# A change to a kernel

A Trainium2 kernel in raw Bass. Each change is traced through the code before it is run; then its result is given, and at the end why.

## The inputs

From the reference program:

~~~python
D_MODEL = 1024
BATCH = 1
SEQ = 256
DEPTH = 2
CTX_LEN = 256
GRID_W = 64
N_MIXERS = 4
ALPHA = (2 * DEPTH) ** 0.25
BETA = (8 * DEPTH) ** -0.25
LN_EPS = 1e-5
ATT_HEADS = 8
ATT_HEAD_DIM = D_MODEL // (2 * ATT_HEADS)
ROPE_THETA = 10000.0
Q_BLOCK = 128
POOL_WINDOWS = (2, 4, 8, 16)
POOL_GROUP = D_MODEL // len(POOL_WINDOWS)
FFT_GROUPS = 4
FFT_GROUP = D_MODEL // FFT_GROUPS
HY_BANDS = 16
HY_EMB = 2 * HY_BANDS + 1
HY_FILTER_HIDDEN = 64
HY_TARGET = 1e-2
HY_FAST = 0.3
HY_SLOW = 1.5
N_EXPERTS = 16
N_GROUPS = 4
EXPERTS_PER_GROUP = N_EXPERTS // N_GROUPS
TOP_K = 2
D_EXPERT = 1024
MOE_BLOCK = 256
kernel_name = "hybrid_diffusion_interleaved_moe_trunk"
_drawn_inputs = setup_inputs
def setup_inputs(seed: int = 0) -> dict:
    key = jax.random.key(seed)
    ks = list(jax.random.split(key, 40))
    f32 = jnp.float32
    def nrm(i, shape, s):
        return jax.random.normal(ks[i], shape, f32) * s
    nA, nB, nC, nD = n_layers_of(0), n_layers_of(1), n_layers_of(2), n_layers_of(3)
    D = D_MODEL
    return {
        "x": nrm(0, (BATCH, SEQ, D), 1.0),
        "c": nrm(1, (BATCH, D), 1.0),
        "ctx": nrm(2, (BATCH, CTX_LEN, D), 1.0),
        "c_ctx": nrm(3, (D,), 1.0),
        "mod_w": nrm(4, (DEPTH, D, 6 * D), 0.3 * D ** -0.5),
        "mod_b": nrm(5, (DEPTH, 6 * D), 0.02),
        "ln_g": 1.0 + nrm(6, (DEPTH, 2, D), 0.02),
        "ln_b": nrm(7, (DEPTH, 2, D), 0.02),
        "attn_wqkv": nrm(8, (nA, D, 3 * D), D ** -0.5),
        "attn_wo": nrm(9, (nA, D, D), BETA * D ** -0.5),
        "attn_lam": nrm(10, (nA, 4, ATT_HEAD_DIM), 0.1),
        "attn_subln": 1.0 + nrm(11, (nA, 2 * ATT_HEAD_DIM), 0.02),
        "pool_w": nrm(12, (nB, len(POOL_WINDOWS), POOL_GROUP, POOL_GROUP), BETA * POOL_GROUP ** -0.5),
        "pool_scale": 1.0 + nrm(13, (nB, D), 0.02),
        "fnet_w": nrm(14, (nC, D, D), BETA * D ** -0.5),
        "fnet_b": nrm(15, (nC, D), 0.02),
        "hy_win": nrm(16, (nD, D, 3 * D), D ** -0.5),
        "hy_bin": nrm(17, (nD, 3 * D), 0.02),
        "hy_conv_w": nrm(18, (nD, 3, 3 * D), 3 ** -0.5),
        "hy_conv_b": nrm(19, (nD, 3 * D), 0.02),
        "hy_f1": nrm(20, (nD, HY_EMB, HY_FILTER_HIDDEN), HY_EMB ** -0.5),
        "hy_fb1": nrm(21, (nD, HY_FILTER_HIDDEN), 0.02),
        "hy_f2": nrm(22, (nD, HY_FILTER_HIDDEN, HY_FILTER_HIDDEN), HY_FILTER_HIDDEN ** -0.5),
        "hy_fb2": nrm(23, (nD, HY_FILTER_HIDDEN), 0.02),
        "hy_f3": nrm(24, (nD, HY_FILTER_HIDDEN, 2 * D), 0.02),
        "hy_freq": 1.0 + nrm(25, (nD, HY_FILTER_HIDDEN), 0.02),
        "hy_skip": nrm(26, (nD, D), 0.1),
        "hy_wo": nrm(27, (nD, D, D), BETA * D ** -0.5),
        "hy_bo": nrm(28, (nD, D), 0.02),
        "router_w": nrm(29, (D, N_EXPERTS), D ** -0.5),
        "router_b": nrm(30, (N_EXPERTS,), 0.01),
        "moe_wg": nrm(31, (DEPTH, N_EXPERTS, D, D_EXPERT), D ** -0.5),
        "moe_wu": nrm(32, (DEPTH, N_EXPERTS, D, D_EXPERT), D ** -0.5),
        "moe_wd": nrm(33, (DEPTH, N_EXPERTS, D_EXPERT, D), BETA * D_EXPERT ** -0.5),
    }
def setup_inputs(seed=0):
    import zlib
    import numpy as np
    out = dict(_drawn_inputs(seed))
    spreads = {}
    factors = {}
    for name, (base, spread) in spreads.items():
        noise = np.random.default_rng([zlib.crc32(name.encode()), seed]).standard_normal(out[name].shape)
        drawn = base * np.exp(spread * noise) if base else spread * noise
        out[name] = __import__('jax').numpy.asarray(drawn.astype(out[name].dtype))
    for name, factor in factors.items():
        out[name] = (out[name] * factor).astype(out[name].dtype)
    return out
~~~

## The kernel

This version passes the check below. Parts that the changes do not touch are left out, as marked.

~~~python
import math
from contextlib import ExitStack
import concourse.bass as bass
from concourse import mybir
F32 = mybir.dt.float32
I32 = mybir.dt.int32
ALU = mybir.AluOpType
ACT = mybir.ActivationFunctionType
AX = mybir.AxisListType.X
P = 128
D = 1024
KT = D // P
TOK = 256
TT = TOK // P
NB = 512
HALF = D // 2
HEADS, HD = 8, 64
HPJ = 4
KEYS = 2 * TOK
KEYT = KEYS // P
NE, NG, EG = 16, 4, 4
SLOTS = 64
DEPTH = 2
ALPHA = (2 * DEPTH) ** 0.25
EPS = 1e-5
LAM_INIT = 0.8 - 0.6 * math.exp(-0.3 * 0)
SCALE = HD ** -0.5
NMOD = 6 * D // NB
SH1, SC1, G1, SH2, SC2, G2 = range(6)
RING = 10
SHIFT = 2
UNIT = 4096
EU = 6
BAND = P + 8
PHASE_A = ([("mod", m) for m in (0, 2, 1, 3)]
           + [(k, j) for j in range(2) for k in ("k", "q", "v")] + [("wo", 0), ("wo", 1)])
A_POS = {u: n for n, u in enumerate(PHASE_A)}
NA = len(PHASE_A)
EARLY = {("mod", 0): (2, 1), ("mod", 2): (3, 1), ("k", 0): (0, 1), ("mod", 1): (1, 1), ("mod", 3): (6, 1),
         ("q", 0): (1, 2), ("v", 0): (0, 2), ("k", 1): (1, 3), ("q", 1): (0, 3), ("v", 1): (1, 4), ("wo", 0): (0, 4),
         ("wo", 1): (1, 5)}
FREED_BY = {("q", 0): ("mod", 1), ("v", 0): ("k", 0), ("k", 1): ("q", 0), ("q", 1): ("v", 0), ("v", 1): ("k", 1),
            ("wo", 0): ("q", 1), ("wo", 1): ("v", 1)}
SUMS = [(0, m) for m in range(4, NMOD)] + [(1, m) for m in range(NMOD)]
SUMS0 = NMOD - 4
NSUM = len(SUMS)
SUM_BUFS = 8
BATCH = 4
POOL_UNIT = NE * EU
LAYER_BASE = [0, POOL_UNIT + 1]
PAIRS = NE // 2
GROUPS = [(kind, j, t) for j in range(2) for kind, n in (("k", 4), ("q", 2), ("v", 4)) for t in range(n)]
# ... lines 53 to 57 left out
QK = [g for g, (kind, _, _) in enumerate(GROUPS) if kind != "v"]
QK_N = {g: n for n, g in enumerate(QK)}
STEPS = [(j, t, h) for j in range(2) for t in range(TT) for h in range(HPJ)]
NS = len(STEPS)
FILL = {s: [] for s in range(NS + 3)}
for _s in range(10):
    FILL[_s].append(("g", 10 + _s))
BATCH_AT = {6: 0, 10: 1, 14: 2, 18: 3, 21: 4}
JOBS = ("cols_0", "g1_0", "g1_1", "cols_1", "gt_0", "joint_0", "joint_1", "rpart", "gt_1")
JOB_AT = {10: (0,), 11: (1,), 12: (2,), 13: (3, 4), 14: (5, 6), 15: (7, 8)}
JOB_BANK = (6, 6, 6, 7, 6, 6, 7, 6, 7)
C_ID, C_TRI, C_ONE, C_IOTA = (P * i for i in range(4))
C_TWO = 4 * P
C_ROW = C_TWO + 2
C_PICK = C_ROW + 63
C_PLUS = C_PICK + NMOD + 16
C_LT = C_PLUS + 1
C_SUM = C_LT + EG * EG
C_EPS = C_SUM + NE
C_FLAT = C_EPS + 1
C_END = C_FLAT + 1
def row_at(m):
    return 32 * (m % 4) + m // 4
# ... lines 81 to 117 left out
def trunk(nc, x, c, ctx, c_ctx, mod_w, mod_b, ln_g, ln_b, attn_wqkv, attn_wo, attn_lam, attn_subln,
          pool_w, pool_scale, router_w, router_b, moe_wg, moe_wu, moe_wd, consts, rope, band, out):
    with ExitStack() as st:
        def sb(name, n, dt=F32, p=P):
            return st.enter_context(nc.sbuf_tensor(name, [p, n], dt))
        sems = {}
        def sem(name):
            if name not in sems:
                sems[name] = st.enter_context(nc.semaphore(name))
            return sems[name]
        ring = sb("ring", RING * UNIT)
        xn = sb("xn", TT * D)
        tra = sb("tra", 2 * D)
        work = sb("work", 2 * D)
        extra = sb("extra", D)
        cst = sb("cst", C_END)
        rows = [sb(f"rows{i}", NB) for i in range(DEPTH)]
        modp = sb("modp", 2 * NB)
        gt0 = sb("gt0", NB)
        rwa = [sb(f"rwa{i}", KT * 32) for i in range(2)]
        rb = sb("rb", NE)
        cols = sb("cols", 472 + 32 + 2)
        stat = sb("stat", 24)
        mv = sb("mv", 6 * TT)
        small = sb("small", 6 * 2 * NE)
        nchunk = sb("nchunk", 1, I32)
        ps = st.enter_context(nc.psum_tensor("ps", [P, 8, NB], F32))
        ident = cst[:, C_ID:C_ID + P]
        joint = modp
        gt = [gt0[:, :], rows[1][:, :]]
        pscale = gt0[:, :]
        rw = rwa[1]
        both = cols[:, 0:224].rearrange("p (s q m) -> p s q m", s=2, q=4)
        mcol = [both[:, :, :, 0:NMOD], cols[:, 224:320].rearrange("p (s q m) -> p s q m", s=2, q=4)]
        ncol = both[:, :, :, NMOD:]
        hcol = cols[:, 472:504].rearrange("p (w h q c) -> p w h q c", w=2, h=2, q=4)
        pcol = cols[:, 504:506]
        acol = [cols[:, 320 + 16 * n:336 + 16 * n].rearrange("p (s q h) -> p s q h", s=2, q=4) for n in range(3)]
        bcol = [cols[:, 368 + 16 * n:384 + 16 * n].rearrange("p (s q h) -> p s q h", s=2, q=4) for n in range(3)]
        xcol = cols[:, 416:464].rearrange("p (b n q h) -> p b n q h", b=2, n=3, q=4)
        flat = cols[:, 464:472]
        def one(a, k, s=0):
            return a[:, s, k % 4, k // 4:k // 4 + 1]
        def xone(b, n, k):
            return xcol[:, b, n, k % 4, k // 4:k // 4 + 1]
        def slot(s):
            return ring[:, s * UNIT:(s + 1) * UNIT]
        hT = ring[:, 4 * UNIT:5 * UNIT].rearrange("p (k t) -> p k t", k=KT)
        kT = ring[:, 5 * UNIT:6 * UNIT].rearrange("p (h t) -> p h t", h=HEADS)
        vv = ring[:, 6 * UNIT:7 * UNIT].rearrange("p (t n) -> p t n", t=KEYT)
        e8, e9 = 8 * UNIT, 9 * UNIT
        qT = [a.rearrange("p (h t) -> p h t", h=HPJ) for a in (ring[:, 7 * UNIT:7 * UNIT + 1024], ring[:, e9:e9 + D])]
        osb = ring[:, 7 * UNIT + 2048:8 * UNIT].rearrange("p (t n) -> p t n", t=TT)
        cin = ring[:, 7 * UNIT + 2048:8 * UNIT].rearrange("p (t n) -> p t n", t=TT)
        sums = ([modp[:, i * NB:(i + 1) * NB] for i in range(2)] + [extra[:, i * NB:(i + 1) * NB] for i in range(2)]
                + [ring[:, e8 + 2 * D + i * NB:e8 + 2 * D + (i + 1) * NB] for i in range(4)])
        nat = [ring[:, e8 + i * NB:e8 + i * NB + NB] for i in range(2)]
        rtmp = [ring[:, e8 + i * NB:e8 + i * NB + NB] for i in (2, 3)]
        gate1 = ring[:, e9 + D:e9 + 2 * D]
        small9 = ring[:, e9 + 2 * D:e9 + 3 * D]
        ybuf = ring[:, e9 + 3 * D:e9 + 4 * D]
        zbuf = [ring[:, e9:e9 + D], small9]
        pr = [work[:, b * 2 * NB:(b + 1) * 2 * NB].rearrange("p (n k) -> p n k", n=2) for b in range(2)]
        att = [tra[:, b * NB:(b + 1) * NB] for b in range(2)]
        aT = [tra[:, (2 + b) * NB:(3 + b) * NB] for b in range(2)]
        oT = [a.rearrange("p (k t) -> p k t", k=KT) for a in (ring[:, e8:e8 + D], tra[:, 0:D])]
        ropes = small9[:, 0:256].rearrange("p (t c n) -> p t c n", t=TT, c=2)
        lamb = small9[:, 256:512]
        ltmp = small9[:, 512:640]
        cs = small9[:, 768:1024]
        mx = small[:, 0:4].rearrange("p (b n) -> p b n", b=2)
        nb = small[:, 4:8].rearrange("p (b n) -> p b n", b=2)
        sm = small[:, 8:12].rearrange("p (b n) -> p b n", b=2)
        rs = small[:, 12:16].rearrange("p (b n) -> p b n", b=2)
        rl = small[:, 16:18]
        ss = small[:, 32:48].rearrange("p (t h) -> p t h", t=TT)
        lam = small[:, 48:56]
        ors = small[:, 64:80].rearrange("p (t h) -> p t h", t=TT)
        subln = small9[:, 640:768]
        crow, csig = work[0:2 * KT, 0:P], work[0:2 * KT, P:2 * P]
        nT = tra[:, :].rearrange("p (k t) -> p k t", k=KT)
        poolT = tra[:, :].rearrange("p (k t) -> p k t", k=KT)
        xT8 = work[:, :].rearrange("p (k t) -> p k t", k=KT)
        xg = [tra[:, b * D:(b + 1) * D].rearrange("p (k s) -> p k s", k=KT) for b in range(2)]
        hmid = work[:, 0:NB]
        hTt = work[:, NB:2 * NB].rearrange("p (j s) -> p j s", j=4)
        ysb = work[:, 2 * NB:3 * NB]
        sig = work[:, 3 * NB:4 * NB]
        sgat = extra[:, 0:TT * P].rearrange("p (t s) -> p t s", t=TT)
        ssc = extra[:, TT * P:2 * TT * P].rearrange("p (t s) -> p t s", t=TT)
        swT = [extra[:, NB + 256 * b:NB + 256 * b + 256] for b in range(2)]
        lparts = extra[:, NB:NB + TOK]
        pair = extra[:, NB + TOK:NB + 2 * TOK]
        pair_a = pair[:, 0:TT * NG * EG * EG]
        pair_b = pair[:, TT * NG * EG * EG:]
        prob = small[:, 0:32].rearrange("p (t e) -> p t e", t=TT)
        sel = small[:, 32:64].rearrange("p (t e) -> p t e", t=TT)
        wgt = small[:, 64:96].rearrange("p (t e) -> p t e", t=TT)
        rt = small[:, 128:160].rearrange("p (t e) -> p t e", t=TT)
        gs = small[:, 160:168].rearrange("p (t g) -> p t g", t=TT)
        gt2 = small[:, 168:176].rearrange("p (t g) -> p t g", t=TT)
        col = small[:, 176:186]
        def ring_slot(v):
            return (v + SHIFT) % RING, v // RING + 1
        def landed(eng, v):
            s, n = ring_slot(v)
            eng.wait_ge(sem(f"ring_loaded_{s}"), 16 * n)
        def used(eng, v):
            eng.wait_ge(sem("unit_used"), NA + v + 1)
        def early_used(eng, unit):
            eng.wait_ge(sem("unit_used"), A_POS[unit] + 1)
        def score_bank(s):
            return 0 if s in (10, 12, 14) else 2
        def group_done(eng, g):
            kind, j, t = GROUPS[g]
            if t == (1 if kind == "q" else 3):
                early_used(eng, (kind, j))
            else:
                eng.wait_ge(sem("qkv_done"), sum(1 for k2, _, t2 in GROUPS[:g + 1] if t2 != (1 if k2 == "q" else 3)))
        def mixed(eng, t, h):
            if t == 0:
                eng.wait_ge(sem("mix_done"), 2)
            else:
                early_used(eng, ("wo", h))
        def normed(eng, n, t, h=None):
            if t == 0 or h == 0:
                eng.wait_ge(sem("norm_act"), 3 * n + (3 if t else 1 if h == 0 else 2))
            else:
                if h is None:
                    eng.wait_ge(sem("norm_act"), 3 * n + 3)
                eng.wait_ge(sem("norm_dve"), n + 1)
        def in_order(n, to, src):
            if n == 1:
                return to, src
            return to.rearrange("p (k f) -> p f k", k=4), src.rearrange("p (f k) -> p f k", k=4)
        def first_unit(layer, e):
            return LAYER_BASE[layer] + e * EU
        def further(eng, layer, chunk, body, first=None, end=None):
            eng.wait_ge(sem("routed"), layer + 1)
            chunks = eng.value_load(nchunk[0:1, 0:1], min_val=0, max_val=TOK // SLOTS - 1)
            with eng.If(chunks > 0):
                if first is not None:
                    first()
                with eng.Fori(0, chunks) as ci:
                    if chunk is not None:
                        chunk(ci)
                    with eng.Fori(0, NE) as e:
                        body(ci * NE + e, e)
                if end is not None:
                    end()
        def columns(w, n):
            return w[:, n * NB:(n + 1) * NB].rearrange("(k p) n -> p k n", p=P)
        def acc_bank(g):
            return g if g < 4 else g % 2
        block = st.enter_context(nc.Block())
        @block.sync
        def _(sp):
            def load(dst, src, s):
                sp.dma_start(dst, src).then_inc(s, 16)
            load(crow[0:KT], c.rearrange("a (k p) -> (a k) p", p=P), sem("c_loaded"))
            load(crow[KT:2 * KT], c_ctx.rearrange("(k p) -> k p", p=P), sem("c_loaded"))
            load(cst[:, :], consts, sem("consts_loaded"))
            def load_early(unit):
                kind, i = unit
                if unit in FREED_BY:
                    early_used(sp, FREED_BY[unit])
                w, n = {"mod": (mod_w[0], i), "q": (attn_wqkv[0], i), "k": (attn_wqkv[0], 2 + i),
                        "v": (attn_wqkv[0], 4 + i), "wo": (attn_wo[0], i)}[kind]
                s, _ = EARLY[unit]
                load(slot(s).rearrange("p (k n) -> p k n", k=KT), columns(w, n), sem(f"early_loaded_{s}"))
            load(xn[:, :].rearrange("p (t n) -> p t n", t=TT), x[0].rearrange("(t p) n -> p t n", p=P), sem("x_loaded"))
            for unit in EARLY:
                load_early(unit)
                if unit == ("mod", 2):
                    load(cin, ctx[0].rearrange("(t p) n -> p t n", p=P), sem("ctx_loaded"))
            def slot_free(v):
                if v < 2:
                    sp.wait_ge(sem("summed"), NSUM - 1 + v)
                elif v == 2:
                    early_used(sp, ("v", 1))
                elif v == 3:
                    sp.wait_ge(sem("scores_done"), NS)
                elif v == 4:
                    sp.wait_ge(sem("pv_done"), NS)
                elif v == 5:
                    sp.wait_ge(sem("oT_done"), 2 * TT)
                elif v == 6:
                    sp.wait_ge(sem("mix_done"), 2)
                elif v == 7:
                    normed(sp, 0, 1)
                elif v < RING:
                    sp.wait_ge(sem("unit_used"), NA - RING + v + 1)
                else:
                    used(sp, v - RING)
            def load_expert(layer, e):
                for n in range(EU):
                    v = first_unit(layer, e) + n
                    slot_free(v)
                    s, _ = ring_slot(v)
                    src = (moe_wg, moe_wu, moe_wd)[n // 2][layer, e, (n % 2) * HALF:(n % 2 + 1) * HALF, :]
                    load(slot(s).rearrange("p (k n) -> p k n", k=4), src.rearrange("(p k) n -> p k n", p=P),
                         sem(f"ring_loaded_{s}"))
            def further_loads(layer):
                def body(n, e):
                    used(sp, first_unit(layer, NE) - 1)
                    sp.wait_ge(sem(f"x{layer}_down"), n + 1)
                    for u in range(EU):
                        w = (moe_wg, moe_wu, moe_wd)[u // 2][layer]
                        src = w[bass.ds(e, 1), (u % 2) * HALF:(u % 2 + 1) * HALF, :].rearrange("e (p k) n -> p (e k) n", p=P)
                        load(slot(u).rearrange("p (k n) -> p k n", k=4), src, sem(f"x{layer}_loaded"))
                further(sp, layer, None, body, end=lambda: sp.wait_ge(sem("further_done"), layer + 1))
            for layer in range(DEPTH):
                for e in range(NE):
                    load_expert(layer, e)
                further_loads(layer)
                if layer == 0:
                    slot_free(POOL_UNIT)
                    s, _ = ring_slot(POOL_UNIT)
                    load(slot(s)[:, 0:2048].rearrange("p (k n) -> p k n", k=KT),
                         pool_w[0].rearrange("g (k p) n -> p (g k) n", p=P), sem("pool_loaded"))
                    load(slot(s)[:, 2048:2048 + TT * 4 * BAND], band, sem(f"ring_loaded_{s}"))
            for t in range(TT):
                for h in range(2):
                    sp.wait_ge(sem("out_ready"), 2 * t + h + 1)
                    load(out[0, t * P:(t + 1) * P, h * NB:(h + 1) * NB], xn[:, t * D + h * NB:t * D + (h + 1) * NB],
                         sem("stored"))
            sp.wait_ge(sem("stored"), 16 * 2 * TT)
        @block.gpsimd
        def _(pool):
            for n, (layer, m) in enumerate(SUMS):
                s = 2 + n % 2
                if n < 2:
                    pool.wait_ge(sem("unit_used"), s - 1)
                    pool.wait_ge(sem("early_loaded_6"), 16)
                else:
                    pool.wait_ge(sem("summed"), n - 1)
                pool.dma_start(slot(s).rearrange("p (k n) -> p k n", k=KT), columns(mod_w[layer], m))\
                    .then_inc(sem(f"sum_loaded_{n % 2}"), 16)
            pool.wait_ge(sem("job_out"), len(JOBS))
            pool.wait_ge(sem("pool_loaded"), 16)
            pw = slot(ring_slot(POOL_UNIT)[0])[:, 0:2048].rearrange("p (g k n) -> p g k n", g=4, k=2)
            for g in range(4):
                gate = joint[:, g * TOK:(g + 1) * TOK].unsqueeze(1).to_broadcast([P, 2, TOK])
                nc.gpsimd.tensor_tensor(pw[:, g], pw[:, g], gate, ALU.mult).then_inc(sem("pool_gated"), 1)
        @block.tensor
        def _(pe):
            mm = nc.tensor.matmul
            def bank(b, p0=0, p1=P, n0=0, n1=NB):
                return ps[p0:p1, b, n0:n1]
            def turn_blocks(b, src, n=4):
                for k in range(n):
                    last = nc.tensor.transpose(bank(b, 0, P, k * P, k * P + P), src[:, k * P:k * P + P], ident)
                return last
            def early(unit):
                s, n = EARLY[unit]
                pe.wait_ge(sem(f"early_loaded_{s}"), 16 * n)
                return slot(s).rearrange("p (k n) -> p k n", k=KT)
            def pick(row, m=P):
                return cst[:, C_ID + row:C_ID + row + 1].to_broadcast([P, m])
            pe.wait_ge(sem("consts_loaded"), 16)
            pe.wait_ge(sem("crow_ready"), 1)
            nc.tensor.transpose(bank(7, 0, P, 0, 2 * KT), crow, cst[0:2 * KT, C_ID:C_ID + 2 * KT])\
                .then_inc(sem("ccol_done"), 1)
            def turn_tokens(i):
                src = xn[:, i * D:(i + 1) * D] if i < TT else cin[:, i - TT, :]
                for b in range(2):
                    part = 2 * i + b
                    if part == 3:
                        pe.wait_ge(sem("cs_ready"), 2)
                    if part >= 4:
                        pe.wait_ge(sem("hT_copied"), part - 3)
                    turn_blocks(4 + part % 4, src[:, b * NB:(b + 1) * NB]).then_inc(sem("hT_done"), 1)
            def mod_parts(i):
                w = early(PHASE_A[i])
                for r in range(2):
                    for g in range(4):
                        k = 4 * r + g
                        last = mm(bank((0, 1, 4, 5)[i], 32 * g, 32 * g + 32), cs[:, 32 * k:32 * k + 32], w[:, k, :],
                                  start=(r == 0), stop=(r == 1), skip_group_check=True)
                last.then_inc(sem("unit_used"), 1)
            def mod_columns(i):
                m, bk = PHASE_A[i][1], (2, 3, 6, 7)[i]
                pe.wait_ge(sem("modp_copied"), i + 1)
                for q in range(4):
                    mm(bank(bk, 0, P, 2 * q, 2 * q + 2), sums[i % 2][:, q * P:q * P + P], cst[:, C_TWO:C_TWO + 2],
                       start=True, stop=False, skip_group_check=True)
                    last = mm(bank(bk, 0, P, 2 * q, 2 * q + 2), rows[0][:, q * P:q * P + P], pick(row_at(m), 2),
                              start=False, stop=True, skip_group_check=True)
                last.then_inc(sem("hcols_done"), 1)
            def row_batch(b):
                pe.wait_ge(sem("summed"), BATCH * b + BATCH)
                if b == SUMS0 // BATCH:
                    pe.wait_ge(sem("rows_ready"), 1)
                for g in range(4):
                    n = BATCH * b + g
                    j = SUMS[n][1] // 4
                    last = mm(bank(7, 32 * g, 32 * g + 32), cst[:, C_ROW + 31 - j:C_ROW + 63 - j], sums[n % SUM_BUFS],
                              start=n < 4 or SUMS0 <= n < SUMS0 + 4, stop=True, skip_group_check=True)
                last.then_inc(sem("row_done"), 1)
            pe.wait_ge(sem("x_loaded"), 16)
            for i in range(TT):
                turn_tokens(i)
            pe.wait_ge(sem("rows_loaded_0"), 6 * 16)
            for i in range(2):
                mod_parts(i)
                mod_columns(i)
            pe.wait_ge(sem("ctx_loaded"), 16)
            for i in range(TT, KEYT):
                turn_tokens(i)
            def out_of_psum(g):
                e, n = EVAC[g]
                pe.wait_ge(sem(f"qkv_out_{e}"), n + 1)
            def finish(g, ins):
                kind, _, t = GROUPS[g]
                ins.then_inc(sem("unit_used" if t == (1 if kind == "q" else 3) else "qkv_done"), 1)
            def half_group(g, part):
                kind, j, t = GROUPS[g]
                w = early((kind, j))
                pe.wait_ge(sem("lat_ready" if t < TT else "ctx_ready"), 4 * part + 4)
                for k in range(4 * part, 4 * part + 4):
                    last = mm(bank(acc_bank(g)), hT[:, k, t * P:t * P + P], w[:, k, :], start=(k == 0), stop=(k == KT - 1))
                if part == 1:
                    finish(g, last)
            def group(g):
                kind, j, t = GROUPS[g]
                w = early((kind, j))
                out_of_psum(g - 4 if g < 6 else g - 2)
                for k in range(KT):
                    last = mm(bank(acc_bank(g)), hT[:, k, t * P:t * P + P], w[:, k, :], start=(k == 0), stop=(k == KT - 1))
                finish(g, last)
            def turn(g):
                if g in QK_N:
                    n = QK_N[g]
                    out_of_psum(g)
                    if n:
                        pe.wait_ge(sem("qkT_copied"), n)
                    turn_blocks(6, nat[n % 2]).then_inc(sem("qkT_done"), 1)
            half_group(0, 0)
            half_group(1, 0)
            pe.wait_ge(sem("hT_copied"), 2 * KEYT)
            mod_parts(2)
            half_group(2, 0)
            mod_columns(2)
            mod_parts(3)
            half_group(3, 0)
            mod_columns(3)
            for g in range(10):
                if g < 4:
                    half_group(g, 1)
                else:
                    group(g)
                if g:
                    turn(g - 1)
                if g in BATCH_AT:
                    row_batch(BATCH_AT[g])
            def scores(s):
                j, t, h = STEPS[s]
                pe.wait_ge(sem("qkT_copied"), 6 * (j + 1))
                if s == 10:
                    out_of_psum(18)
                    out_of_psum(19)
                elif s:
                    pe.wait_ge(sem("exp_done"), 2 * (s if s < 10 else s - 1))
                for n in range(2):
                    rows_n = slice(HD * n, HD * n + HD)
                    last = mm(bank(score_bank(s) + n), qT[j][rows_n, h, t * P:t * P + P],
                              kT[rows_n, HPJ * j + h, :], start=True, stop=True)
                last.then_inc(sem("scores_done"), 1)
            def turn_probs(s):
                pe.wait_ge(sem("att_ready"), s + 1)
                if s:
                    pe.wait_ge(sem("aT_copied"), s)
                turn_blocks(4, att[s % 2]).then_inc(sem("aT_done"), 1)
            def values(s):
                j, t, h = STEPS[s]
                hh = HPJ * j + h
                pe.wait_ge(sem("aT_copied"), s + 1)
                out_of_psum(9 if j == 0 else 19)
                if s:
                    pe.wait_ge(sem("o_copied"), s)
                for k in range(KEYT):
                    last = mm(bank(5, 0, P, 0, P), aT[s % 2][:, k * P:k * P + P], vv[:, k, hh * P:hh * P + P],
                              start=(k == 0), stop=(k == KEYT - 1))
                last.then_inc(sem("pv_done"), 1)
            prev = 9
            def turn_heads(t):
                pe.wait_ge(sem("o_normed"), t + 1)
                if t == 0:
                    pe.wait_ge(sem("job_out"), len(JOBS))
                for b in range(2):
                    turn_blocks((6, 4)[t] + b, osb[:, t, b * NB:(b + 1) * NB]).then_inc(sem("oT_done"), 1)
            def project(t, h):
                wo = early(("wo", h))
                pe.wait_ge(sem("oT_copied"), 2 * (t + 1))
                for k in range(KT):
                    last = mm(bank(2 * t + h), oT[t][:, k, :], wo[:, k, :], start=(k == 0), stop=(k == KT - 1))
                last.then_inc(sem("unit_used" if t else "mix_done"), 1)
            def columns_of(bk, src, n):
                c0 = 0
                for every in (src[:, :].rearrange("p (q f) -> p q f", q=4), src[:, :].rearrange("p (f q) -> p q f", q=4)):
                    for q in range(4):
                        last = mm(bank(bk, 0, P, c0, c0 + n), every[:, q, :], cst[:, C_PICK:C_PICK + n], start=True, stop=True,
                                  skip_group_check=True)
                        c0 += n
                return last
            def job(i):
                bk = JOB_BANK[i]
                before = [n for n in range(i) if JOB_BANK[n] == bk]
                if before:
                    pe.wait_ge(sem("job_out"), before[-1] + 1)
                what = JOBS[i]
                if i == 0:
                    pe.wait_ge(sem("qkT_copied"), len(QK))
                    pe.wait_ge(sem("rows_ready"), 1)
                kind, _, n = what.partition("_")
                if kind == "g1":
                    last = mm(bank(bk), pick(row_at(2 * G1 + int(n))), rows[0][:, :], start=True, stop=True)
                elif kind == "cols":
                    if n == "1":
                        pe.wait_ge(sem("rows_ready"), 2)
                    last = columns_of(bk, rows[int(n)], (NMOD + 16, NMOD)[int(n)])
                elif kind == "joint":
                    last = mm(bank(bk), pick(row_at(2 * G1 + int(n))), rows[1][:, :], start=True, stop=True)
                elif kind == "gt":
                    for h in range(2):
                        last = mm(bank(bk, SLOTS * h, SLOTS * h + SLOTS), pick(row_at(2 * G2 + h), SLOTS), rows[int(n)][:, :],
                                  start=True, stop=True, skip_group_check=True)
                else:
                    pe.wait_ge(sem("cols_ready"), 1)
                    pe.wait_ge(sem("router_loaded"), 48)
                    pe.wait_ge(sem("rw_padded"), 1)
                    for layer in range(DEPTH):
                        for r in range(2):
                            for g in range(4):
                                k = 4 * r + g
                                last = mm(bank(bk, 32 * g, 32 * g + 32, layer, layer + 1), rw[:, 32 * k:32 * k + 32],
                                          one(bcol[2 * layer], k, 1), start=(r == 0), stop=(r == 1), skip_group_check=True)
                last.then_inc(sem("job_done"), 1)
            for s in range(NS + 3):
                for kind, i in FILL[s]:
                    group(i)
                    turn(prev)
                    prev = i
                if 10 + s in BATCH_AT:
                    row_batch(BATCH_AT[10 + s])
                if s < NS:
                    scores(s)
                if 2 <= s < NS + 2:
                    turn_probs(s - 2)
                if s >= 3:
                    values(s - 3)
                if s == NS:
                    turn_heads(0)
                    project(0, 0)
                for i in JOB_AT.get(s, ()):
                    job(i)
            project(0, 1)
            pe.wait_ge(sem("aT_copied"), NS)
            pe.wait_ge(sem("o_copied"), NS)
            turn_heads(1)
            for h in range(2):
                project(1, h)
            pe.wait_ge(sem("job_out"), len(JOBS))
            NT_BANK = (4, 6, 5, 7)
            def keep_clock(bk, n):
                for _ in range(n):
                    mm(bank(bk), ident, cst[:, 0:NB], start=True, stop=True, skip_group_check=True)
            def open_sums(t, k, start):
                to = bank(2 * t + k // 4)
                to = to.rearrange("p (f k) -> p k f", k=4) if start else to.rearrange("p (k f) -> p k f", k=4)
                return mm(to[:, k % 4, :], xT8[:, k, t * P:t * P + P], ident, start=start and k % 4 == 0, stop=True,
                          skip_group_check=True)
            def route(layer):
                n = 2 * layer
                for part in range(2 * TT):
                    t, b = part // 2, part % 2
                    normed(pe, n, t, b)
                    turn_blocks(NT_BANK[part], xn[:, t * D + b * NB:t * D + (b + 1) * NB]).then_inc(sem("nT_done"), 1)
                    if part == 1:
                        keep_clock(NT_BANK[2], 3)
                keep_clock(0, 1)
                pe.wait_ge(sem("nT_act"), 2 * (layer + 1))
                pe.wait_ge(sem("nT_dve"), 2 * (layer + 1))
                pe.wait_ge(sem("rw_ready"), 2)
                for r in range(2):
                    for g in range(4):
                        k = 4 * r + g
                        last = mm(bank(4, 32 * g, 32 * g + 32, 0, TOK), rwa[layer][:, 32 * k:32 * k + 32],
                                  nT[:, k, :], start=(r == 0), stop=(r == 1), skip_group_check=True)
                last.then_inc(sem("parts_done"), 1)
                pe.wait_ge(sem("parts_copied"), layer + 1)
                for t in range(TT):
                    last = mm(bank(5, 0, P, NE * t, NE * t + NE), lparts[:, t * P:t * P + P], cst[:, C_SUM:C_EPS],
                              start=True, stop=True, skip_group_check=True)
                last.then_inc(sem("logits_done"), 1)
                for k in range(KT):
                    pe.wait_ge(sem("xT8_act"), (KT + 4) * layer + k + 1)
                    for t in range(TT):
                        open_sums(t, k, True)
                pe.wait_ge(sem("sel_ready"), layer + 1)
                tri, every = cst[:, C_TRI:C_TRI + P], cst[:, C_ONE:C_ONE + P]
                for lhs, t, c, first, end in ((tri, 0, 0, 1, 1), (every, 0, 1, 1, 0), (tri, 1, 1, 0, 1),
                                              (every, 0, 2, 1, 0), (every, 1, 2, 0, 1)):
                    last = mm(bank(6, 0, P, NE * c, NE * c + NE), lhs, sel[:, t, :], start=bool(first), stop=bool(end),
                              skip_group_check=True)
                last.then_inc(sem("rank_done"), 1)
            def gather(bk, b, slots=P):
                for k in range(4):
                    for t in range(TT):
                        c0 = t * D + b * NB + k * P
                        last = mm(bank(bk, 0, P, k * P, k * P + slots), xn[:, c0:c0 + P], sgat[:, t, 0:slots],
                                  start=(t == 0), stop=(t == TT - 1), skip_group_check=True)
                return last
            def two_halves(b, lhs, w, k0):
                for k in range(4):
                    for h in range(2):
                        last = mm(ps[SLOTS * h:SLOTS * h + SLOTS, b, :], lhs(k0 + k), w[:, k, h * NB:(h + 1) * NB],
                                  start=(k0 + k == 0), stop=(k0 + k == KT - 1), skip_group_check=True)
                return last
            def scatter(sw):
                for t in range(TT):
                    for h in range(2):
                        last = mm(bank(2 * t + h), sw[SLOTS * h:SLOTS * h + SLOTS, t * P:t * P + P],
                                  ysb[SLOTS * h:SLOTS * h + SLOTS, :], start=False, stop=True, skip_group_check=True)
                return last
            def turn_hidden():
                every = hmid.rearrange("p (f k) -> p k f", k=4)
                for k in range(4):
                    last = nc.tensor.transpose(bank(7, 0, P, k * P, k * P + P), every[:, k, :], ident)
                return last
            def turn_weights():
                for t in range(TT):
                    last = nc.tensor.transpose(bank(4, 0, P, t * P, t * P + P), ssc[:, t, :], ident)
                return last
            def slots_in(pb, e2):
                return lambda k: xg[pb][:, k, SLOTS * e2:SLOTS * e2 + SLOTS]
            def h_tile(k):
                return hTt[:, k % 4, SLOTS * (k // 4):SLOTS * (k // 4) + SLOTS]
            def ring_unit(v):
                landed(pe, v)
                return slot(ring_slot(v)[0]).rearrange("p (k n) -> p k n", k=4)
            def last_row(bk, row):
                return mm(bank(bk), pick(row), rows[0][:, :], start=True, stop=True)
# ... lines 661 to 711 left out
                def first():
                    pe.drain().then_inc(sem(f"x{layer}_down"), 1)
                    pe.drain().then_inc(sem(f"x{layer}_scattered"), 1)
                further(pe, layer, None, body, first)
                pe.drain().then_inc(sem("further_done"), 1)
            def pool_layer():
# ... lines 718 to 724 left out
                for t in range(TT):
                    s0 = 0 if t == 0 else TOK - BAND
                    normed(pe, 1, t)
                    for k in range(KT):
                        last = mm(bank(4 + k // 2, 0, P, k % 2 * TOK + s0, k % 2 * TOK + s0 + BAND),
                                  xn[:, t * D + k * P:t * D + k * P + P], bd[:, t, k // 2, :],
                                  start=(t == 0 and k % 2 == 0), stop=(t == 1), skip_group_check=True)
                        if t == 1 and k % 2 == 1:
                            last.then_inc(sem("poolT_done"), 1)
                for k in range(KT):
                    for t in range(TT):
                        last = nc.tensor.transpose(bank(k // 2, 0, P, k % 2 * TOK + t * P, k % 2 * TOK + t * P + P),
                                                   xn[:, t * D + k * P:t * D + k * P + P], ident)
                    if k % 2 == 1:
                        last.then_inc(sem("xT8_turned"), 1)
# ... lines 740 to 774 left out
        def _(act):
            def bank(b, n0=0, n1=NB):
                return ps[:, b, n0:n1]
            def load(dst, src, s):
                act.dma_start(dst, src).then_inc(sem(s), 16)
            load(small9[:, 0:256], rope, "attn_small_loaded")
            load(lamb, attn_lam[0].rearrange("a b -> (a b)").partition_broadcast(P), "attn_small_loaded")
            load(subln, attn_subln[0].partition_broadcast(P), "attn_small_loaded")
            for b in range(2):
                load(rw[:, P * b:P * b + P].rearrange("p (k n) -> p k n", k=4)[:, :, 0:NE],
                     router_w[HALF * b:HALF * b + HALF, :].rearrange("(p k) n -> p k n", p=P), "router_loaded")
            load(rb[:, 0:NE], router_b.partition_broadcast(P), "router_loaded")
            act.wait_ge(sem("rows_cleared"), 3)
            for layer in range(DEPTH):
                by_group = mod_b[layer].rearrange("(j g n) -> g j n", g=4, n=NB)
                for g in range(4):
                    load(rows[layer][32 * g:32 * g + 3, :], by_group[g], f"rows_loaded_{layer}")
                if layer == 0:
                    load(rows[0][4:12, :], ln_g.rearrange("a b (m n) -> (a b m) n", n=NB), "rows_loaded_0")
                    load(rows[0][12:20, :], ln_b.rearrange("a b (m n) -> (a b m) n", n=NB), "rows_loaded_0")
            for h in range(2):
                r = row_at(2 * G1 + h)
                load(pscale[r:r + 1, :], pool_scale[:, h * NB:(h + 1) * NB], "pscale_loaded")
            act.wait_ge(sem("c_loaded"), 32)
            nc.scalar.activation(csig, crow, ACT.Sigmoid).then_inc(sem("csig_ready"), 1)
            def copy_tokens(i):
                for b in range(2):
                    part = 2 * i + b
                    act.wait_ge(sem("hT_done"), part + 1)
                    nc.scalar.copy(hT[:, 4 * b:4 * b + 4, i * P:i * P + P],
                                   bank(4 + part % 4).rearrange("p (k t) -> p k t", k=4)).then_inc(sem("hT_copied"), 1)
            for i in range(KEYT):
                copy_tokens(i)
            act.wait_ge(sem("hT_copied"), 2 * KEYT)
            for k in range(KT):
                if k % 4 == 0:
# ... lines 811 to 814 left out
            def evacuate(g):
                kind, j, t = GROUPS[g]
                if EVAC[g][0] != "act":
                    return
                group_done(act, g)
                if kind == "v":
                    dst = vv[:, t, j * NB:(j + 1) * NB]
                else:
                    n = QK_N[g]
                    act.wait_ge(sem("qkT_done"), n - 1)
                    dst = nat[n % 2]
                nc.scalar.copy(dst, bank(acc_bank(g))).then_inc(sem("qkv_out_act"), 1)
            def copy_turned(g):
                if g in QK_N:
                    kind, j, t = GROUPS[g]
                    act.wait_ge(sem("qkT_done"), QK_N[g] + 1)
                    src = bank(6).rearrange("p (h t) -> p h t", h=HPJ)
                    if kind == "k":
                        last = nc.scalar.copy(kT[:, HPJ * j:HPJ * (j + 1), t * P:t * P + P], src)
                    else:
                        last = nc.scalar.copy(qT[j][:, :, t * P:t * P + P], src)
                    last.then_inc(sem("qkT_copied"), 1)
# ... lines 837 to 843 left out
            def heads_std(t):
                act.wait_ge(sem("ss_ready"), t + 1)
                nc.scalar.activation(ors[:, t, :], ss[:, t, :], ACT.Sqrt).then_inc(sem("ostd_ready"), 1)
            def copy_heads(t):
                for b in range(2):
                    act.wait_ge(sem("oT_done"), 2 * t + b + 1)
                    nc.scalar.copy(oT[t][:, 4 * b:4 * b + 4, :],
                                   bank((6, 4)[t] + b).rearrange("p (k t) -> p k t", k=4)).then_inc(sem("oT_copied"), 1)
# ... lines 852 to 879 left out
            def std(n, t):
                act.wait_ge(sem("var_ready"), TT * n + t + 1)
                m_ = mv[:, 6 * t:6 * t + 6]
                nc.scalar.activation(m_[:, 3:4], m_[:, 1:2], ACT.Sqrt, bias=cst[:, C_EPS:C_EPS + 1])\
                    .then_inc(sem("std_ready"), 1)
            def norm(n, t, h):
                if h == 0:
                    act.wait_ge(sem("rstd_ready"), TT * n + t + 1)
                m_ = mv[:, 6 * t:6 * t + 6]
                src = zbuf[t][:, h * NB:(h + 1) * NB] if n == 0 else bank(2 * t + h)
                to, src = in_order(n, xn[:, t * D + h * NB:t * D + (h + 1) * NB], src)
                nc.scalar.activation(to, src, ACT.Identity, bias=m_[:, 4:5], scale=m_[:, 2:3]).then_inc(sem("norm_act"), 1)
            def norms(n):
                std(n, 0)
                norm(n, 0, 0)
                norm(n, 0, 1)
                std(n, 1)
                norm(n, 1, 0)
            def warm(func):
                nc.scalar.activation(mv[:, 5:6], cst[:, C_EPS:C_EPS + 1], func)
            def residual(n, k, src):
                return nc.scalar.activation(xT8[:, k, :], src, ACT.Identity, bias=xone(1, n, k), scale=xone(0, n, k))
            def gathered(layer, i, bk, b):
                act.wait_ge(sem("gather_done"), 2 * PAIRS * layer + i + 1)
                for k in range(4):
                    kk = 4 * b + k
                    nc.scalar.activation(xg[i // 2 % 2][:, kk, :], bank(bk, k * P, k * P + P), ACT.Identity,
                                         bias=one(bcol[2 * layer], kk, 1), scale=one(acol[2 * layer], kk, 1))\
                        .then_inc(sem("xg_copied"), 1)
            def expert(layer, e):
                v = first_unit(layer, e)
                used(act, v + 1)
                nc.scalar.activation(sig, bank(4), ACT.Sigmoid).then_inc(sem("sig_ready"), 1)
                if e // 2 + 1 < PAIRS:
                    gathered(layer, 2 * (e // 2 + 1) + e % 2, 6, e % 2)
                elif layer == DEPTH - 1:
                    h = e % 2
                    act.wait_ge(sem("lng_spread"), h + 1)
                    nc.scalar.copy(joint[:, h * NB:(h + 1) * NB], bank(6)).then_inc(sem("lng_copied"), 1)
            def further_experts(layer):
                def body(n, e):
                    act.wait_ge(sem(f"x{layer}_up"), n + 1)
                    nc.scalar.activation(sig, bank(4), ACT.Sigmoid).then_inc(sem(f"x{layer}_sig"), 1)
                further(act, layer, None, body)
# ... lines 924 to 962 left out
        def _(dve):
            v_ = nc.vector
            chain = [0]
            def link(ins):
                chain[0] += 1
                ins.then_inc(sem("dve_chain"), 1)
                dve.wait_ge(sem("dve_chain"), chain[0])
            def bank(b, n0=0, n1=NB):
                return ps[:, b, n0:n1]
# ... lines 972 to 977 left out
            dve.wait_ge(sem("ccol_done"), 1)
            csv = cs[:, :].rearrange("p (k n) -> p k n", k=KT)
            for b in range(2):
                v_.tensor_copy(csv[:, :, 16 * b:16 * b + 16],
                               bank(7, KT * b, KT * b + KT).unsqueeze(2).to_broadcast([P, KT, 16]))\
                    .then_inc(sem("cs_ready"), 1)
            def lat_half(part):
                for k in range(4 * part, 4 * part + 4):
                    h_ = hT[:, k, 0:TOK]
                    v_.tensor_scalar(h_, h_, hcol[:, 1, part, k % 4, 0:1], hcol[:, 0, part, k % 4, 0:1], ALU.mult, ALU.add)\
                        .then_inc(sem("lat_ready"), 1)
# ... lines 989 to 1017 left out
            def rows_sum(layer):
                dve.wait_ge(sem("row_done"), (SUMS0, NSUM)[layer] // BATCH)
                dve.wait_ge(sem(f"rows_loaded_{layer}"), (6, 4)[layer] * 16)
                r_ = rows[layer][:, :]
                total = v_.scalar_tensor_tensor(out=r_, in0=r_, scalar=cst[:, C_PLUS:C_PLUS + 1], in1=bank(7), op0=ALU.add,
                                                op1=ALU.add)
                if layer == 1:
                    dve.wait_ge(sem("pscale_loaded"), 32)
                    link(total)
                    total = v_.tensor_tensor(r_, r_, pscale, ALU.mult)
                total.then_inc(sem("rows_ready"), 1)
# ... lines 1029 to 1062 left out
            def norm_heads(t):
                dve.wait_ge(sem("o_copied"), NS - (TT - 1 - t) * HPJ)
                dve.wait_ge(sem("o_squared"), NS - (TT - 1 - t) * HPJ)
                v_.tensor_scalar(ss[:, t, :], ss[:, t, :], 1.0 / P, EPS, ALU.mult, ALU.add).then_inc(sem("ss_ready"), 1)
                dve.wait_ge(sem("ostd_ready"), t + 1)
                link(v_.reciprocal(ors[:, t, :], ors[:, t, :]))
                o3 = osb[:, t, :].rearrange("p (h n) -> p h n", h=HEADS)
                link(v_.tensor_tensor(o3, o3, ors[:, t, :].unsqueeze(2).to_broadcast([P, HEADS, P]), ALU.mult))
                v_.tensor_tensor(o3, o3, subln.unsqueeze(1).to_broadcast([P, HEADS, P]), ALU.mult)\
                    .then_inc(sem("o_normed"), 1)
# ... lines 1073 to 1106 left out
            def scaled_router(layer):
                four = lambda a: a[:, :].rearrange("p (h q n) -> p h q n", h=2, q=4)
                a_ = acol[2 * layer][:, 1].rearrange("p q h -> p h q").unsqueeze(3).to_broadcast([P, 2, 4, 32])
                v_.tensor_tensor(four(rwa[layer]), four(rw), a_, ALU.mult).then_inc(sem("rw_ready"), 1)
# ... lines 1111 to 1143 left out
            def deviation(n, t):
                m_ = mv[:, 6 * t:6 * t + 6]
                dve.wait_ge(sem("std_ready"), TT * n + t + 1)
                link(v_.reciprocal(m_[:, 2:3], m_[:, 3:4]))
                v_.scalar_tensor_tensor(out=m_[:, 4:5], in0=m_[:, 0:1], scalar=-1.0, in1=m_[:, 2:3], op0=ALU.mult,
                                        op1=ALU.mult).then_inc(sem("rstd_ready"), 1)
            def spread(n, t):
                v_.bn_aggr(mv[:, 6 * t:6 * t + 2], stat[:, 12 * t:12 * t + 12]).then_inc(sem("var_ready"), 1)
            def stats(t, h, src):
                return v_.bn_stats(stat[:, 12 * t + 6 * h:12 * t + 6 * h + 6], src)
            def norm(n, src):
                m_ = mv[:, 6:12]
                dve.wait_ge(sem("rstd_ready"), TT * n + 2)
                to, src = in_order(n, xn[:, D + NB:2 * D], src)
                v_.tensor_scalar(to, src, m_[:, 0:1], m_[:, 2:3], ALU.subtract, ALU.mult)\
                    .then_inc(sem("norm_dve"), 1)
            def attention_norm():
                for t in range(TT):
                    for h in range(2):
                        c0, c1 = h * NB, (h + 1) * NB
                        x_, z, y = xn[:, t * D + c0:t * D + c1], zbuf[t][:, c0:c1], ybuf[:, c0:c1]
                        mixed(dve, t, h)
                        link(v_.tensor_tensor(y, bank(2 * t + h), gate1[:, c0:c1], ALU.mult))
# ... lines 1167 to 1173 left out
            def sums_norm(n, ready):
                for t in range(TT):
                    for h in range(2):
                        ready(t, h)
                        link(stats(t, h, bank(2 * t + h)))
                        if (t, h) == (1, 0):
                            deviation(n, 0)
                    spread(n, t)
                deviation(n, 1)
                norm(n, bank(3))
            def last_norm(n):
# ... lines 1185 to 1188 left out
                for t in range(TT):
                    m_ = mv[:, 6 * t:6 * t + 6]
                    dve.wait_ge(sem("var_ready"), TT * n + t + 1)
                    for h in range(2):
                        z = xn[:, t * D + h * NB:t * D + (h + 1) * NB]
                        dve.wait_ge(sem("lng_copied"), h + 1)
                        link(v_.scalar_tensor_tensor(out=z, in0=bank(2 * t + h), scalar=m_[:, 0:1],
# ... lines 1196 to 1203 left out
            def rank_of(e, t):
                return small[:, bass.ds(e + (128 + NE * t), 1)]
            def pick_rows(e, e2):
                for t in range(TT):
                    last = v_.tensor_scalar(sgat[:, t, SLOTS * e2:SLOTS * e2 + SLOTS], iota[:, 0:SLOTS], rank_of(e, t), None,
                                            ALU.is_equal)
                return last
            def pick_weights(e):
                for t in range(TT):
                    last = v_.tensor_scalar(ssc[:, t, :], iota, rank_of(e, t), small[:, bass.ds(e + (64 + NE * t), 1)],
                                            ALU.is_equal, ALU.mult)
                return last
# ... lines 1216 to 1270 left out
            def weights_out(q):
                dve.wait_ge(sem("sw_turned"), q + 1)
                v_.tensor_copy(swT[q % 2], bank(4, 0, TT * P)).then_inc(sem("swT_copied"), 1)
# ... lines 1274 to 1296 left out
                def chunk(ci):
                    ci_now[0] = ci
                    v_.tensor_scalar(small[:, 128:160], small[:, 128:160], -float(SLOTS), None, ALU.add)\
                        .then_inc(sem(x_ + "shifted"), 1)
# ... lines 1301 to 1342 left out
_INS = ["x", "c", "ctx", "c_ctx", "mod_w", "mod_b", "ln_g", "ln_b", "attn_wqkv", "attn_wo", "attn_lam", "attn_subln",
        "pool_w", "pool_scale", "router_w", "router_b", "moe_wg", "moe_wu", "moe_wd"]
def kernel(**inputs):
# ... lines 1346 to 1352 left out
    for name, a in given.items():
        arrays[f"in_{name}"] = a
        args.append(nc.dram_tensor(f"in_{name}", a.shape, mybir.dt.from_np(a.dtype), kind="ExternalInput").ap())
    args.append(nc.dram_tensor("out_latent", (1, TOK, D), F32, kind="ExternalOutput").ap())
# ... lines 1357 to 1360 left out
~~~

## The check

Each version is built for the chip and then run in the instruction-level simulator with its race detector on. The run must end, and the outputs must be finite and agree with the reference within bounds. A version can fail by a data race, a semaphore race, a deadlock, NaN or inf, wrong values, a read of memory that it has not written, or a refusal by the build. The simulator fills memory that was never written with NaN and refuses most reads of bytes that still belong to an earlier tile. The race detector takes semaphore waits and drains, with what follows from them, as order. Queue order serves between TensorE's matmuls and transposes, except in the row-tile case below; on another engine it does not order a compute instruction's write after an earlier compute instruction's read, whatever the distance. It also counts as data races, when nothing orders them, two engines on one PSUM bank and 32-partition quadrant, reads included; two matmuls from different row tiles of one tiling mode into one bank and quadrant; and two Pool instructions in which different Q7 cores both read or both write the same 16 partitions, the cores being counted from each operand's start partition. A wait on an engine's compute instruction covers its earlier compute instructions. Most reads of SBUF or PSUM bytes last written under another tensor's name are refused, padding included.

## Change 1, to the kernel above

~~~diff
--- before.py
+++ after.py
@@ -285,10 +285,12 @@
                         "v": (attn_wqkv[0], 4 + i), "wo": (attn_wo[0], i)}[kind]
                 s, _ = EARLY[unit]
                 load(slot(s).rearrange("p (k n) -> p k n", k=KT), columns(w, n), sem(f"early_loaded_{s}"))
-            load(xn[:, :].rearrange("p (t n) -> p t n", t=TT), x[0].rearrange("(t p) n -> p t n", p=P), sem("x_loaded"))
             for unit in EARLY:
                 load_early(unit)
                 if unit == ("mod", 2):
+                    load(xn[:, :].rearrange("p (t n) -> p t n", t=TT), x[0].rearrange("(t p) n -> p t n", p=P),
+                         sem("x_loaded"))
+                if unit == ("k", 0):
                     load(cin, ctx[0].rearrange("(t p) n -> p t n", p=P), sem("ctx_loaded"))
             def slot_free(v):
                 if v < 2:
@@ -414,16 +416,14 @@
                     last = mm(bank(7, 32 * g, 32 * g + 32), cst[:, C_ROW + 31 - j:C_ROW + 63 - j], sums[n % SUM_BUFS],
                               start=n < 4 or SUMS0 <= n < SUMS0 + 4, stop=True, skip_group_check=True)
                 last.then_inc(sem("row_done"), 1)
+            mod_parts(0)
+            pe.wait_ge(sem("rows_loaded_0"), 6 * 16)
+            mod_columns(0)
             pe.wait_ge(sem("x_loaded"), 16)
+            mod_parts(1)
             for i in range(TT):
                 turn_tokens(i)
-            pe.wait_ge(sem("rows_loaded_0"), 6 * 16)
-            for i in range(2):
-                mod_parts(i)
-                mod_columns(i)
-            pe.wait_ge(sem("ctx_loaded"), 16)
-            for i in range(TT, KEYT):
-                turn_tokens(i)
+            mod_columns(1)
             def out_of_psum(g):
                 e, n = EVAC[g]
                 pe.wait_ge(sem(f"qkv_out_{e}"), n + 1)
@@ -454,6 +454,9 @@
                     turn_blocks(6, nat[n % 2]).then_inc(sem("qkT_done"), 1)
             half_group(0, 0)
             half_group(1, 0)
+            pe.wait_ge(sem("ctx_loaded"), 16)
+            for i in range(TT, KEYT):
+                turn_tokens(i)
             pe.wait_ge(sem("hT_copied"), 2 * KEYT)
             mod_parts(2)
             half_group(2, 0)
~~~

### Trace

1. The hunks in order.
   - Sync queue: the `xn` load moves from before the `EARLY` loop to after unit `("mod", 2)`. The `cin` load moves from after `("mod", 2)` to after `("k", 0)`. Semaphores `x_loaded` and `ctx_loaded` are touched.
   - PE head: `mod_parts(0)`, the `rows_loaded_0` wait and `mod_columns(0)` now come first. Then come the `x_loaded` wait, `mod_parts(1)`, both latent `turn_tokens` and `mod_columns(1)`. Banks 0, 2, 1, 4-7 and 3 are touched, with `cs`, `rows[0]` and `sums`.
   - PE later: the `ctx_loaded` wait and `turn_tokens(2)`, `turn_tokens(3)` move after `half_group(0, 0)` and `half_group(1, 0)`.

2. Sync queue. `EARLY` runs mod0 (slot 2), mod2 (slot 3), k0 (slot 0), mod1 (slot 1), mod3 (slot 6), then q0. Only q0 onward is in `FREED_BY`. q0 waits `unit_used` 3, given by `mod_parts(2)`, whose unit mod1 was queued before it. `xn` and `cin` are both queued before q0, so no load that PE needs for reaching `mod_parts(2)` stands behind that wait. `cin` lies in the upper half of slot 7, which no early unit uses. This hunk closes.

3. Does every operand of the first `mod_parts(0)` have its writer waited for? The matmul reads `cs[:, 32 * k:32 * k + 32]`, `w[:, k, :]` and writes bank 0. The weights are covered by `early_loaded_2` at 16. `cs` is `small9[:, 768:1024]`, in slot 9. Its writer is the vector queue: `v_.tensor_copy(csv[:, :, 16 * b:16 * b + 16], ...)`, twice, each `.then_inc(sem("cs_ready"), 1)`.

4. Which waits has PE passed by then? They are `consts_loaded` 16, `crow_ready` 1 and `early_loaded_2` 16. After `crow_ready`, PE itself issues the transpose into bank 7 that gives `ccol_done`. DVE waits `ccol_done` 1 and only then writes `cs`. All three PE waits therefore concern events that do not follow the `cs` write: `crow_ready` precedes the transpose, and the mod0 DMA depends on no semaphore.

5. Where was that order before? In the old code `turn_tokens(1)` has part 3 with `pe.wait_ge(sem("cs_ready"), 2)`, and both `turn_tokens` calls preceded `mod_parts(0)`. Now `turn_tokens(1)` runs after `mod_parts(0)` and `mod_parts(1)`. For `mod_parts(0)` the next waits, `rows_loaded_0` and `modp_copied`, come after its matmuls are issued.

6. Could timing or queue order stand in? The Trainium skill's architecture page says the engines have their own instruction streams and synchronise only through semaphores. A large mod0 load may arrive after the `cs` copies, but that is no order. So `mod_parts(0)` reads all 256 columns of `cs` on PE while DVE's write is unordered: a read-write conflict on the same SBUF bytes. If mod0 lands early, the matmul would read the bytes before they are written; on any timing the detector lacks the edge.

7. `mod_parts(1)` reads `cs` too. Before it PE has passed `mod_columns(0)` with `modp_copied` 1. The copying queue's lines are left out, so whether that implies `cs_ready` cannot be settled; `mod_parts(0)` does not depend on it.

8. Banks elsewhere. Part 3 still waits `cs_ready` 2 before overwriting bank 7, so the DVE read there is safe. Bank 0 is used by `mod_parts(0)` and reused by `half_group(0, 0)`; the wait `modp_copied` 1 in `mod_columns(0)` stands between. Bank 1 has `modp_copied` 2 in `mod_columns(1)`. Context parts 4-7 wait `hT_copied` 1 to 4 for banks 4-7, and `mod_parts(2)` into bank 4 follows `hT_copied` 8.

9. Could the moved context turns deadlock? `half_group(0, 0)` needs `lat_ready` 4 and reads t=0; `half_group(1, 0)` reads t=1, also latent. `lat_half` needs latent copies, parts 0-3, and the `hcol` values from `mod_columns(0)` and `mod_columns(1)`, all earlier on PE. ACT copies parts in order and gives `hT_copied` 4 without context. The waits of DVE before `lat_half` are left out, so a wait for all eight parts cannot be excluded; no printed line shows one.

10. Semaphore counts: `unit_used` still rises mod0, mod2, then mod1 and mod3, and `hcols_done` keeps its order, so the gpsimd waits 1 and 2 keep their meaning.

11. Weighing: the unordered read of `cs` by `mod_parts(0)` is certain from the printed lines and comes first on the PE queue. An early NaN read is possible by timing only, and a deadlock rests on unseen lines. The forecast is a data race between DVE's `cs` copies and the first modulation matmuls.

Verdict before the run: it fails with a data race (chance of passing: 4 in 100).

### Result

The version failed with a data race.

~~~text
RaceCondition: Single-core race (core 0)
WRITE(ring) without proper synchronization with prior op READ(ring) which is PE instruction #2, but this WRITE is only synchronized with PE instructions through #1.
Prior Instruction I-633 :  PE Matmult wait:S[early_loaded_2]>=16 out=[dt.float32@ps_set:[[4096, 32], [1, 512]]] in=[dt.float32@ring_set+8192:[[40960, 128], [1, 512]], dt.float32@ring_set+39680:[[40960, 128], [1, 32]]] start_tensor_calc=True stop_tensor_calc=False tile_size=(128, 32) tile_position=(0, 0) 
Current Instruction I-5123 : DVE TensorCopy wait:S[ccol_done]>=1 out=[dt.float32@ring_set+39680:[[40960, 128], [32, 8], [1, 16]]] in=[dt.float32@ps_set+3584:[[4096, 128], [1, 8], [0, 16]]]  update:S[cs_ready]++1
~~~

## Trying a fix

Steps 3 to 6 found this fault. `ring_set+39680` is `cs`; I-633 is the first `mod_parts(0)` matmul, PE #2, and I-5123 the `cs` copy, ordered only after transpose #1. The repair needs `cs_ready` 2 before `mod_parts(0)`, which covers `mod_parts(1)` too.

~~~diff
--- before.py
+++ after.py
@@ -417,4 +417,5 @@
                               start=n < 4 or SUMS0 <= n < SUMS0 + 4, stop=True, skip_group_check=True)
                 last.then_inc(sem("row_done"), 1)
+            pe.wait_ge(sem("cs_ready"), 2)
             mod_parts(0)
             pe.wait_ge(sem("rows_loaded_0"), 6 * 16)
~~~

Both `cs` copies are counted before PE reads `cs`, so all four `mod_parts` calls follow the writes. The copies need only `ccol_done`, which PE gives earlier, so the wait closes no cycle. No count changes, and the later wait at part 3 stays true. The remaining risk is a left-out vector wait ahead of `modp_copied` or `lat_half` that expects token copies now issued later; the printed lines make this unlikely. Chance of passing: 85 in 100.

The patched version passed the check.

The run confirms that both `cs` copies now precede the reads in `mod_parts` and that no deadlock follows; the patched version was not run on a chip. The patch cures the fault and gives up no part of the change: each `cs[:, 32 * k:32 * k + 32]` spans both 16-column copies, so the count 2 is needed. The wait at part 3 is now redundant. That the copies "need only `ccol_done`" passes over left-out lines 972 to 977 earlier on the vector queue.

## Why change 1 failed

Engines run in parallel and are ordered only by semaphores, as the Trainium skill's architecture page says; across engines the check counts semaphore waits and drains, with what follows from them, as order. Before the change, part 3's `cs_ready` wait, inside `turn_tokens(1)`, protected the `mod_parts` reads that followed on the PE queue.

On a chip (not run), a weight load landing before the copies would let the matmul use bytes not yet written, so the harm is real though dependent on timing.

The trace in hindsight. Steps 3 to 6 decided it, and they hold. The counts hold when redone: `x_loaded` and `ctx_loaded` queued before q0, bank reuse behind `modp_copied`, `hT_copied` 8 before `mod_parts(2)`. Step 7's doubt about `mod_parts(1)` and step 9's possible wait for all eight parts rested on left-out lines. The patched version keeps the moved context turns and passed, so step 9's deadlock does not occur there; in it `mod_parts(1)` follows the new wait in PE order, so step 7's question no longer arises.

To carry over. When an engine's work is hoisted above another block, list the semaphore waits inside the block it passes, and check whether the hoisted reads or writes relied on one of them, here `cs_ready` inside `turn_tokens`.
